# A change to a kernel

A Trainium2 kernel in Tile for eight cores. Each change is traced through the code before it is run; then its result is given, and at the end why.

## The inputs

From the reference program:

~~~python
D_MODEL = 1024
BATCH = 1
SEQ = 2048
DEPTH = 1
CHUNK = 64
Q_BLOCK = 128
EPS = 1e-6
FOX_HEADS = 8
FOX_HD = 64
FOX_W = FOX_HEADS * FOX_HD
MLA_HEADS = 8
MLA_NOPE = 64
MLA_ROPE = 32
MLA_V = 64
Q_LORA = 256
KV_LORA = 128
ROPE_THETA = 10000.0
MLA_W = MLA_HEADS * MLA_V
MIX_W = FOX_W + MLA_W
IN_SIZES = (FOX_W, FOX_W, FOX_W, FOX_HEADS, Q_LORA, KV_LORA, MLA_ROPE)
IN_COLS = int(sum(IN_SIZES))
IN_SPLITS = [int(s) for s in np.cumsum(IN_SIZES)[:-1]]
D_FF = 4 * D_MODEL
kernel_name = "hymba_fox_mla_sqrelu_block"
_drawn_inputs = setup_float32
def setup_float32(seed: int = 0) -> dict:
    key = jax.random.key(0)
    ks = jax.random.split(key, 16)
    L = DEPTH
    def w(k, shape, fan_in):
        return jax.random.normal(k, shape, jnp.float32) * fan_in ** -0.5
    def gain(k, shape):
        return 1.0 + 0.05 * jax.random.normal(k, shape, jnp.float32)
    return {
        "x": jax.random.normal(ks[0], (BATCH, SEQ, D_MODEL), jnp.float32),
        "g_mix": gain(ks[1], (L, D_MODEL)),
        "w_in": w(ks[2], (L, D_MODEL, IN_COLS), D_MODEL),
        "b_f": 3.0 + 0.5 * jax.random.normal(ks[3], (L, FOX_HEADS), jnp.float32),
        "g_q": gain(ks[4], (L, Q_LORA)),
        "w_q_up": w(ks[5], (L, Q_LORA, MLA_HEADS * (MLA_NOPE + MLA_ROPE)), Q_LORA),
        "g_kv": gain(ks[6], (L, KV_LORA)),
        "w_kv_up": w(ks[7], (L, KV_LORA, MLA_HEADS * (MLA_NOPE + MLA_V)), KV_LORA),
        "w_o": w(ks[8], (L, MIX_W, D_MODEL), MIX_W),
        "g_mlp": gain(ks[9], (L, D_MODEL)),
        "w_ff1": w(ks[10], (L, D_MODEL, D_FF), D_MODEL),
        "w_ff2": w(ks[11], (L, D_FF, D_MODEL), D_FF),
        "g_final": gain(ks[12], (D_MODEL,)),
    }
def setup_float32(seed=0):
    import zlib
    import numpy as np
    out = dict(_drawn_inputs(seed))
    spreads = {}
    factors = {'g_mix': 2.825, 'g_q': 8.0, 'g_kv': 8.0, 'g_mlp': 4.827}
    for name, (base, spread) in spreads.items():
        noise = np.random.default_rng([zlib.crc32(name.encode()), seed]).standard_normal(out[name].shape)
        drawn = base * np.exp(spread * noise) if base else spread * noise
        out[name] = __import__('jax').numpy.asarray(drawn.astype(out[name].dtype))
    for name, factor in factors.items():
        out[name] = (out[name] * factor).astype(out[name].dtype)
    return out
def setup_inputs():
    return {k: jnp.asarray(v).astype(jnp.bfloat16) for k, v in setup_float32(0).items()}
~~~

## The kernel

This version passes the check below.

~~~python
from contextlib import ExitStack
import numpy as np
import concourse.bass as bass
from concourse import mybir
from concourse.replica_groups import get_cc_xor_peer_info
F32 = mybir.dt.float32
F16 = mybir.dt.float16
BF = mybir.dt.bfloat16
ALU = mybir.AluOpType
ACT = mybir.ActivationFunctionType
AX = mybir.AxisListType
SAFE = 1e-30
GROUPS = [list(range(8))]
def input_shard_spec():
    return {}
def _consts():
    pos = np.arange(2048, dtype=np.float32)
    inv = (np.float32(10000.0) ** (-np.arange(16, dtype=np.float32) / np.float32(16))).astype(np.float32)
    ang = (pos[:, None] * inv[None, :]).astype(np.float32)
    cos, sin = np.cos(ang).astype(np.float32), np.sin(ang).astype(np.float32)
    c32 = np.concatenate([cos, cos], axis=1).T
    s32 = np.concatenate([sin, sin], axis=1).T
    csT = np.stack([np.tile(c32, (4, 1)), np.tile(s32, (4, 1))], axis=1).reshape(128, 4096)
    csR = np.concatenate([cos, cos, -sin, sin], axis=1).copy()
    ident = np.eye(128, dtype=np.float32)
    q = np.arange(128)[:, None]
    k = np.arange(128)[None, :]
    mf = np.where(k > q, -1e30, 0.0).astype(np.float32)
    mm = np.where((k // 64) > (q // 64), -1e30, 0.0).astype(np.float32)
    big = np.concatenate([ident, mf, mm], axis=1)
    a = np.arange(16) % 2 * 8 + np.arange(16) // 2
    U = (a[:, None] < a[None, :]).astype(np.float32)
    augf = np.zeros((33, 8, 2, 2, 128), np.float32)
    augf[0, :, 0], augf[1, :, 0] = -64.0, -1.0
    augf[2, :, 1], augf[3, :, 1] = 64.0, 1.0
    augf[32, :, 1] = -1.0
    augm = np.zeros((2, 8, 2, 2, 128), np.float32)
    augm[0, :, 1] = -1.0
    augm[1, :, 0, :, 0:64] = 1.0
    augm[1, :, 1, :, 64:128] = -60000.0
    augf, augm = (a.transpose(0, 2, 1, 3, 4) for a in (augf, augm))
    return csT, csR, big, U, augf.reshape(33, 4096), augm.reshape(2, 4096)
def kernel(tc, ins, outs):
    nc = tc.nc
    out = outs[0]
    csT, csR, big_np, U_np, augf_np, augm_np = _consts()
    with ExitStack() as es:
        def sb(name, bufs=1, **kw):
            return es.enter_context(tc.sbuf_pool(name=name, bufs=bufs, **kw))
        main = sb("main")
        qkp = tc.sbuf_pool(name="qk", bufs=1, side="right")
        qk = qkp.__enter__()
        ps = {
            n: es.enter_context(tc.psum_pool(name=f"ps_{n}", bufs=k)) for n, k in (("s", 2), ("g", 2), ("a", 2), ("m", 1), ("f", 1))
        }
        PE, POOL, DVE, ACTE = (getattr(mybir.EngineType, n) for n in ("PE", "Pool", "DVE", "Activation"))
        def pt(n, shape=(128, 512), dt=F32):
            return ps[n].tile(list(shape), dt, name=n)
        turn = [0]
        def pany():
            turn[0] += 1
            return pt("sga"[turn[0] % 3])
        qkf = qk.tile([128, 2, 8, 2, 128], F16, name="QKF")
        qkm = qk.tile([128, 2, 8, 2, 128], F16, name="QKM")
        QKF, QKM = (a[:].rearrange("p w r t i -> p r w t i") for a in (qkf, qkm))
        VALL = qk.tile([128, 8, 2, 2, 65], F16, name="VALL")
        FALL = main.tile([16, 128], F32, name="FALL")
        OTA = main.tile([128, 8, 128], F16, name="OTA")
        OTB = main.tile([128, 8, 128], F16, name="OTB")
        OT = [OTA, OTB]
        YA = nc.dram_tensor("ya", [8, 128, 1024], BF)
        ccs = ExitStack()
        cc = ccs.enter_context(
            tc.collective(
                replica_groups=GROUPS,
                sems=9,
                shared_outs=[qkf[0:64], qkm[0:96], VALL[:], FALL[:], OTA[:], OTB[:], YA[:, :, :]],
            )
        )
        def after(ins, dep):
            if dep is not None:
                tc.add_manual_dep(
                    ins.ins, dep.ins.name,
                    mybir.DependencyInfo(mybir.DependencyClass.Sync, mybir.DependencyReason.DATA), reason="paced load",
                )
        d_big = nc.inline_tensor(big_np.astype(mybir.dt.np(BF)), name="cbig")
        d_U = nc.inline_tensor(U_np, name="cU")
        d_csT = nc.inline_tensor(csT, name="ccsT")
        d_csR = nc.inline_tensor(csR, name="ccsR")
        d_augf = nc.inline_tensor(augf_np.astype(np.float16), name="caugf")
        d_augm = nc.inline_tensor(augm_np.astype(np.float16), name="caugm")
        p1 = tc.sbuf_pool(name="p1", bufs=1, side="right")
        p1c = p1.__enter__()
        bigc = main.tile([128, 384], BF, name="bigc")
        win = p1c.tile([128, 8, 1960], BF, name="win")
        win_d = ins["w_in"][0].rearrange("(k p) c -> p k c", p=128)
        xs = [main.tile([128, 1024], BF, name=f"x{t}") for t in range(2)]
        gall = p1c.tile([19, 128], BF, name="gall")
        warm = p1c.tile([128, 512], BF, name="warm")
        nc.vector.memset(warm[:], 0.0)
        nc.vector.memset(qkf[96:128], 0.0)
        nc.vector.memset(qkm[96:128], 0.0)
        pid = nc.scalar.partition_id()
        for t in range(2):
            nc.scalar.dma_start(out=xs[t][:], in_=ins["x"][0, bass.ds(pid * 128 + t * 1024, 128), :])
        nc.sync.dma_start(out=bigc[:], in_=d_big[:, :])
        nc.sync.dma_start(out=gall[0:8], in_=ins["g_mix"][0].rearrange("(k p) -> k p", p=128))
        nc.sync.dma_start(out=gall[8:10], in_=ins["g_q"][0].rearrange("(k p) -> k p", p=128))
        nc.sync.dma_start(out=gall[10:11], in_=ins["g_kv"][0].rearrange("(k p) -> k p", p=128))
        nc.sync.dma_start(out=gall[11:19], in_=ins["g_mlp"][0].rearrange("(k p) -> k p", p=128))
        nc.sync.dma_start(out=win[:, :, 1536:1960], in_=win_d[:, :, 1536:1960])
        csr = p1c.tile([128, 2, 64], F32, name="csr")
        cst = p1c.tile([128, 2, 2, 128], F32, name="cst")
        bf_ = main.tile([8, 1], F32, name="bf")
        bfh = main.tile([8, 1], BF, name="bfh")
        U = p1c.tile([16, 16], F32, name="U")
        gfin = main.tile([128, 1024], BF, name="gfin")
        pid_g = nc.gpsimd.partition_id()
        nc.gpsimd.dma_start(out=csr[:], in_=d_csR[:, :].rearrange("(t r) c -> r t c", t=2)[bass.ds(pid_g * 128, 128), :, :])
        nc.sync.dma_start(out=bfh[:], in_=ins["b_f"][0].rearrange("(k p) -> k p", p=1))
        for lo in (0, 256, 512, 768):
            nc.sync.dma_start(out=win[:, :, lo:lo + 256], in_=win_d[:, :, lo:lo + 256])
        nc.gpsimd.dma_start(
            out=cst[:].rearrange("p w t i -> p (w t) i"),
            in_=d_csT[:, :].rearrange("c (w r) -> c w r", w=4)[:, :, bass.ds(pid_g * 128, 128)],
        )
        wqr = p1c.tile([128, 2, 8, 96], BF, name="wqr")
        wkr = p1c.tile([128, 8, 2, 64], BF, name="wkr")
        wqn = p1c.tile([128, 2, 512], BF, name="wqn")
        wqp = p1c.tile([128, 2, 2, 256], BF, name="wqp")
        wkv = p1c.tile([128, 2, 8, 64], BF, name="wkv")
        nc.sync.dma_start(
            out=wqr[:].rearrange("p k h c -> p k (h c)"), in_=ins["w_q_up"][0].rearrange("(k p) c -> p k c", p=128)
        )
        nc.sync.dma_start(out=wkr[:].rearrange("p h w d -> p (h w d)"), in_=ins["w_kv_up"][0])
        nc.sync.dma_start(out=U[:], in_=d_U[:, :])
        nc.sync.dma_start(out=qkf[64:97].rearrange("p w r t i -> p (w r t i)"), in_=d_augf[:, :])
        for n, row in enumerate((96, 127)):
            nc.sync.dma_start(out=qkm[row:row + 1].rearrange("p w r t i -> p (w r t i)"), in_=d_augm[n:n + 1, :])
        nc.sync.dma_start(out=win[:, :, 1024:1536], in_=win_d[:, :, 1024:1536])
        idb = bigc[:, 0:128]
        maskf = bigc[:, 128:256]
        maskm = bigc[:, 256:384]
        id16 = main.tile([128, 128], F16, name="id16")
        gT = main.tile([128, 19], F32, name="gT")
        gm, glat, gml = gT[:, 0:8], gT[:, 8:11], gT[:, 11:19]
        mhalf = main.tile([128, 2], F32, name="mhalf")
        one = main.tile([128, 1], F16, name="one")
        ones16 = p1c.tile([16, 128], F32, name="ones16")
        sV = p1c.tile([128, 8, 2, 2, 65], F16, name="sV")
        wA = sb("wA")
        wo = wA.tile([128, 8, 1024], BF, name="wo")
        W1 = [wA.tile([128, 8, 1024], BF, name=f"W1_{c}") for c in range(3)]
        junk = p1c.tile([128, 1024], BF, name="junk")
        def rms(ss, n):
            r = main.tile([128, n], F32, name="rstd", bufs=4)
            nc.gpsimd.tensor_scalar(out=r[:], in0=ss[:], scalar1=1e-6, scalar2=None, op0=ALU.add)
            nc.gpsimd.tensor_tensor(out=r[:], in0=r[:], in1=mhalf[:, 0:n], op=ALU.pow)
            return r
        front = ExitStack()
        front.enter_context(tc.manual_schedule(engines={PE, POOL, DVE, ACTE}))
        wp = pt("a")
        for i in range(10):
            nc.tensor.matmul(wp[:], warm[:, 0:128], warm[:], start=True, stop=True)
        nc.gpsimd.memset(mhalf[:], -0.5)
        nc.gpsimd.memset(ones16[:], 1.0)
        nc.gpsimd.memset(one[:], 1.0)
        nc.gpsimd.memset(sV[:, :, :, :, 64:65], 1.0)
        nc.vector.tensor_copy(id16[:], idb)
        nc.scalar.preload_act_table_set("natural_log_exp_and_others")
        hT = p1c.tile([128, 8, 2, 128], F16, name="hT")
        gp = pt("m", (128, 19), BF)
        nc.tensor.transpose(gp[:], gall[:], bigc[0:19, 0:19])
        for i in range(2):
            nc.tensor.matmul(wp[:], warm[:, 0:128], warm[:], start=True, stop=True)
        for t in range(2):
            ss = main.tile([128, 1], F32, name="ss", bufs=4)
            nc.scalar.activation(junk[:], xs[t][:], ACT.Square, scale=1.0 / 32, accum_out=ss[:])
            r = rms(ss, 1)
            dr = p1c.tile([128, 128], F16, name="dr", bufs=2)
            nc.vector.tensor_scalar(out=dr[:], in0=idb, scalar1=r[:, 0:1], scalar2=None, op0=ALU.mult)
            if t == 0:
                nc.vector.tensor_copy(gT[:], gp[:])
            for e in range(2):
                tp = pt("sg"[e], (128, 4, 128))
                for k in range(4):
                    nc.tensor.matmul(
                        tp[:, k, :], xs[t][:, (e * 4 + k) * 128:(e * 4 + k + 1) * 128], dr[:], start=True, stop=True
                    )
                nc.vector.tensor_tensor(
                    out=hT[:, e * 4:e * 4 + 4, t, :], in0=tp[:],
                    in1=gm[:, e * 4:e * 4 + 4].unsqueeze(2).to_broadcast([128, 4, 128]), op=ALU.mult,
                )
        def hTk(k):
            return hT[:, k].rearrange("p t i -> p (t i)")
        latT = p1c.tile([128, 3, 2, 128], F16, name="latT")
        krT = p1c.tile([128, 2, 128], F16, name="krT")
        z = p1c.tile([8, 256], F32, name="z")
        lns = []
        def latents(t):
            pl = pt("a")
            for k in range(8):
                nc.tensor.matmul(pl[:, 0:424], hT[:, k, t, :], win[:, k, 1536:1960], start=(k == 0), stop=(k == 7))
            ss = main.tile([128, 2], F32, name="ss2", bufs=2)
            nc.scalar.activation(junk[:, 0:256], pl[:, 8:264], ACT.Square, scale=1.0 / 16, accum_out=ss[:, 0:1])
            nc.scalar.activation(
                junk[:, 256:384], pl[:, 264:392], ACT.Square, scale=float(128 ** -0.5), accum_out=ss[:, 1:2]
            )
            r = rms(ss, 2)
            ln = p1c.tile([128, 424], F16, name="ln", bufs=2)
            t1 = p1c.tile([128, 32], F32, name="t1", bufs=2)
            t2 = p1c.tile([128, 32], F32, name="t2", bufs=2)
            nc.vector.tensor_copy(ln[:, 416:424], pl[:, 0:8])
            nc.vector.tensor_tensor(out=t1[:], in0=pl[:, 392:424], in1=csr[:, t, 0:32], op=ALU.mult)
            nc.vector.tensor_tensor(out=t2[:, 0:16], in0=pl[:, 408:424], in1=csr[:, t, 32:48], op=ALU.mult)
            nc.vector.tensor_tensor(out=t2[:, 16:32], in0=pl[:, 392:408], in1=csr[:, t, 48:64], op=ALU.mult)
            nc.vector.tensor_tensor(out=ln[:, 384:416], in0=t1[:], in1=t2[:], op=ALU.add)
            nc.vector.tensor_scalar(out=ln[:, 0:256], in0=pl[:, 8:264], scalar1=r[:, 0:1], scalar2=None, op0=ALU.mult)
            nc.vector.tensor_scalar(out=ln[:, 256:384], in0=pl[:, 264:392], scalar1=r[:, 1:2], scalar2=None, op0=ALU.mult)
            lns.append(ln)
        def latents_T(t):
            ln = lns[t]
            tp = pt("f", (128, 4, 128), F16)
            nc.tensor.transpose(tp[0:40, 3, :], ln[:, 384:424], id16[:])
            for k in range(3):
                nc.tensor.transpose(tp[:, k, :], ln[:, k * 128:(k + 1) * 128], id16[:])
            nc.vector.tensor_scalar(
                out=z[:, t * 128:(t + 1) * 128], in0=tp[32:40, 3, :], scalar1=bf_[:, 0:1], scalar2=None, op0=ALU.add
            )
            nc.vector.tensor_copy(krT[64:96, t, :], tp[0:32, 3, :])
            nc.vector.tensor_tensor(
                out=latT[:, :, t, :], in0=tp[:, 0:3, :], in1=glat.unsqueeze(2).to_broadcast([128, 3, 128]), op=ALU.mult
            )
        def latk(k):
            return latT[:, k].rearrange("p t i -> p (t i)")
        sF = p1c.tile([64, 8, 512], F16, name="sF")
        def foxqk(w, cp):
            pq = pany()
            for j in range(2):
                lo = w * 512 + (cp * 2 + j) * 128
                for k in range(8):
                    nc.tensor.matmul(
                        pq[:, j * 256:(j + 1) * 256], win[:, k, lo:lo + 128], hTk(k), start=(k == 0), stop=(k == 7)
                    )
            pv = pq[:].rearrange("p (j f) -> p j f", j=2)
            dst = sF[:, cp * 4:cp * 4 + 4, w * 256:(w + 1) * 256].rearrange("p (j e) f -> p j e f", e=2)
            nc.scalar.copy(dst[:, :, 0, :], pv[0:64])
            nc.vector.tensor_copy(dst[:, :, 1, :], pv[64:128])
        def send_qk(dst, rows, src, w, sem):
            inc = cc.remote_dma_broadcast_einops(
                dst[0:rows, w].rearrange("p r t i -> p r (t i)"), src[0:rows, :, w * 256:(w + 1) * 256],
                remote_sem=cc.sems[sem], rearrange="R p S f -> S p R f",
            )
            cc.wait_inc(cc.sems[sem], inc, acquire=[dst[0:rows, w]])
        def tok(b):
            return b % 8, b // 8
        SC = (0.125, float(96 ** -0.5))
        order = [(hd, b) for hd in range(2) for b in range(8)]
        order += [(0, 8), (0, 9), (1, 8), (0, 10), (1, 9), (0, 11), (1, 10), (0, 12), (1, 11), (0, 13), (1, 12), (0, 14),
                  (0, 15), (1, 13), (1, 14), (1, 15)]
        m16s, mxs, PTs, avs, o_sb = {}, {}, {}, {}, {}
        def s_unit(i, c, redo=False):
            hd, b = order[i]
            QK = QKF if hd == 0 else QKM
            K = 128 if hd == 0 else 127
            R, t = tok(b)
            q = QK[0:K, R, 0, t, :]
            nch = b // 4 + 1
            if c == 0:
                m16s[i] = main.tile([128, 1], F16, name="m16r" if redo else "m16", bufs=2 if redo else 8)
                if nch > 1:
                    mxs[i] = main.tile([128, 4], F32, name="mxr" if redo else "mx", bufs=2 if redo else 8)
            n = min(4, b + 1 - c * 4)
            Rc, tc_ = tok(c * 4)
            s = pt("s")
            last = c == nch - 1
            if hd == 0:
                nc.tensor.matmul(
                    s[:, 0:n * 128], q, QK[0:K, Rc:Rc + n, 1, tc_, :], start=True, stop=not last, skip_group_check=True
                )
                if last:
                    nc.tensor.matmul(
                        s[:, (n - 1) * 128:n * 128], idb, maskf, start=False, stop=True, skip_group_check=True
                    )
            else:
                m = n - 1 if last else n
                if m:
                    nc.tensor.matmul(s[:, 0:m * 128], q, QK[0:K, Rc:Rc + m, 1, tc_, :], start=True, stop=True)
                if last:
                    nc.tensor.matmul(
                        s[:, m * 128:n * 128], QK[:, R, 0, t, :], QK[:, R, 1, t, :], start=True, stop=True
                    )
            dst = m16s[i][:, 0:1] if nch == 1 else mxs[i][:, c:c + 1]
            nc.vector.tensor_reduce(out=dst, in_=s[:, 0:n * 128], axis=AX.X, op=ALU.max)
            if last and nch > 1:
                nc.vector.tensor_reduce(out=m16s[i][:, 0:1], in_=mxs[i][:, 0:nch], axis=AX.X, op=ALU.max)
        near = {}
        def near_scores(b0):
            m = near[b0] = main.tile([128, 4], F16, name="near", bufs=2)
            for e in range(2):
                s = pt("s")
                for j in range(2):
                    b = b0 + e * 2 + j
                    R, t = tok(b)
                    q = QKF[:, R, 0, t, :]
                    Rp, tp = tok(max(b - 1, 0))
                    for n, (Rk, tk, diag) in enumerate(((Rp, tp, b == 0), (R, t, True))):
                        o = s[:, j * 256 + n * 128:j * 256 + n * 128 + 128]
                        nc.tensor.matmul(o, q, QKF[:, Rk, 1, tk, :], start=True, stop=not diag, skip_group_check=True)
                        if diag:
                            nc.tensor.matmul(o, idb, maskf, start=False, stop=True, skip_group_check=True)
                nc.vector.tensor_reduce(
                    out=m[:, e * 2:e * 2 + 2], in_=s[:].rearrange("p (j k) -> p j k", j=2), axis=AX.X, op=ALU.max
                )
        def near_rows(b0):
            R0, t = tok(b0)
            tp = pt("m", (1, 4, 128), F16)
            for j in range(4):
                nc.tensor.transpose(tp[:, j, :], near[b0][:, j:j + 1], id16[:])
            nc.vector.tensor_copy(QKF[96:97, R0:R0 + 4, 0, t, :], tp[:])
        units = [(i, g) for i, (hd, b) in enumerate(order) for g in range(b // 4 + 1)]
        first = {}
        for u, (i, g) in enumerate(units):
            first.setdefault(i, u)
        latents(0)
        latents(1)
        nc.vector.tensor_copy(bf_[:], bfh[:])
        foxqk(0, 0)
        latents_T(0)
        for k in range(2):
            pr = wqp[:, k].rearrange("p w (h c) -> p w h c", c=32)
            nc.vector.tensor_copy(pr[:, 0], wqr[:, k, :, 64:96])
            nc.vector.tensor_scalar(
                out=pr[:, 1, :, 0:16], in0=wqr[:, k, :, 80:96], scalar1=-1.0, scalar2=None, op0=ALU.mult
            )
            nc.vector.tensor_copy(pr[:, 1, :, 16:32], wqr[:, k, :, 64:80])
        foxqk(0, 1)
        latents_T(1)
        az = p1c.tile([8, 256], F32, name="az")
        lf = p1c.tile([8, 256], F32, name="lf")
        nc.vector.scalar_tensor_tensor(out=az[:], in0=z[:], scalar=-1.0, in1=z[:], op0=ALU.mult, op1=ALU.max)
        nc.scalar.activation(az[:], az[:], ACT.Exp, scale=-1.0)
        nc.scalar.activation(az[:], az[:], ACT.Ln, bias=1.0)
        nc.vector.scalar_tensor_tensor(out=lf[:], in0=z[:], scalar=0.0, in1=az[:], op0=ALU.min, op1=ALU.subtract)
        nc.gpsimd.tensor_copy(wkv[:, 1], wkr[:, :, 1])
        for k in range(2):
            nc.gpsimd.tensor_copy(wqn[:, k].rearrange("p (h c) -> p h c", c=64), wqr[:, k, :, 0:64])
        nc.gpsimd.tensor_copy(wkv[:, 0], wkr[:, :, 0])
        inc = cc.remote_dma_broadcast_einops(
            FALL[:], lf[:], remote_sem=cc.sems[0], rearrange="R S (t i) -> S (R t) i", sizes={"t": 2}
        )
        cc.wait_inc(cc.sems[0], inc, acquire=[FALL[:]])
        sM = p1c.tile([128, 8, 512], F16, name="sM")
        nc.gpsimd.tensor_copy(
            sM[64:96, :, 256:512], krT[64:96].rearrange("p t i -> p (t i)").unsqueeze(1).to_broadcast([32, 8, 256])
        )
        send_qk(qkf, 64, sF, 0, 1)
        foxqk(1, 0)
        foxqk(1, 1)
        send_qk(qkf, 64, sF, 1, 7)
        cs = p1c.tile([16, 128], F32, name="cs")
        def cum():
            nc.vector.tensor_tensor_scan(
                out=cs[:], data0=ones16[:], data1=FALL[:], initial=0.0, op0=ALU.mult, op1=ALU.add
            )
        def forget_rows():
            po = pt("m", (128, 1))
            nc.tensor.matmul(po[0:16, :], U[:], cs[:, 127:128], start=True, stop=True)
            off = main.tile([16, 1], F32, name="off")
            nc.vector.tensor_copy(off[:], po[0:16, :])
            nc.vector.tensor_scalar(out=cs[:], in0=cs[:], scalar1=off[:, 0:1], scalar2=8.0, op0=ALU.add, op1=ALU.mult)
            cp_ = p1c.tile([16, 2, 128], F16, name="cp")
            nc.vector.tensor_scalar(out=cp_[:, 0, :], in0=cs[:], scalar1=1.0 / 64, scalar2=None, op0=ALU.mult)
            nc.vector.scalar_tensor_tensor(
                out=cp_[:, 1, :], in0=cp_[:, 0, :], scalar=-64.0, in1=cs[:], op0=ALU.mult, op1=ALU.add
            )
            for w in range(2):
                for row, side in ((64 + w, 1), (66 + w, 0)):
                    (nc.sync if w else nc.scalar).dma_start(
                        out=qkf[row:row + 1, side].rearrange("p r t i -> p (r t) i"),
                        in_=cp_[:, w, :],
                    )
        for t in range(2):
            pv = pany()
            for k in range(8):
                nc.tensor.matmul(pv[:], hT[:, k, t, :], win[:, k, 1024:1536], start=(k == 0), stop=(k == 7))
            if t == 0:
                cum()
            nc.scalar.copy(sV[:, :, 0, t, 0:64], pv[:].rearrange("p (h d) -> p h d", d=64))
            pv = pany()
            nc.tensor.matmul(pv[:], latT[:, 2, t, :], wkv[:, 1].rearrange("p h d -> p (h d)"), start=True, stop=True)
            if t == 0:
                forget_rows()
            nc.scalar.copy(sV[:, :, 1, t, 0:64], pv[:].rearrange("p (h d) -> p h d", d=64))
        inc = cc.remote_dma_broadcast_einops(
            VALL[:].rearrange("p r w t i -> p r (w t i)"),
            sV[:].rearrange("p r w t i -> p r (w t i)"),
            remote_sem=cc.sems[3],
            rearrange="R p S f -> S p R f",
        )
        cc.wait_inc(cc.sems[3], inc, acquire=[VALL[:]])
        def rope(c):
            pq = pany()
            for w in range(2):
                for k in range(2):
                    nc.tensor.matmul(
                        pq[:, w * 256:(w + 1) * 256], wqp[:, k, w, c * 128:(c + 1) * 128], latk(k),
                        start=(k == 0), stop=(k == 1),
                    )
            tab = p1c.tile([128, 2, 256], F32, name="tab", bufs=2)
            nc.vector.tensor_tensor(
                out=tab[:], in0=pq[:].rearrange("p (w f) -> p w f", w=2), in1=cst[:].rearrange("p w t i -> p w (t i)"),
                op=ALU.mult,
            )
            qr = p1c.tile([128, 256], F16, name="qr", bufs=2)
            nc.vector.tensor_tensor(out=qr[:], in0=tab[:, 0], in1=tab[:, 1], op=ALU.add)
            for j in range(4):
                nc.vector.tensor_copy(sM[64:96, c * 4 + j, 0:256], qr[j * 32:(j + 1) * 32])
        rope(0)
        near_scores(0)
        rope(1)
        near_rows(0)
        for src in range(2):
            if src == 1:
                send_qk(qkm, 96, sM, 0, 2)
            for cp in range(2):
                pk = pany()
                for j in range(2):
                    c = cp * 2 + j
                    o = pk[:, j * 256:(j + 1) * 256]
                    if src == 0:
                        for k in range(2):
                            nc.tensor.matmul(o, wqn[:, k, c * 128:(c + 1) * 128], latk(k), start=(k == 0), stop=(k == 1))
                    else:
                        wk = wkv[:, 0, c * 2:c * 2 + 2].rearrange("p h d -> p (h d)")
                        nc.tensor.matmul(o, wk, latk(2), start=True, stop=True)
                pv = pk[:].rearrange("p (j f) -> p j f", j=2)
                dst = sM[0:64, cp * 4:cp * 4 + 4, src * 256:(src + 1) * 256].rearrange("p (j e) f -> p j e f", e=2)
                nc.scalar.copy(dst[:, :, 0, :], pv[0:64])
                if cp == 0 and src == 0:
                    nc.scalar.copy(dst[:, :, 1, :], pv[64:128])
                else:
                    nc.vector.tensor_copy(dst[:, :, 1, :], pv[64:128])
        send_qk(qkm, 96, sM, 1, 8)
        front.close()
        p1.__exit__(None, None, None)
        wB = sb("wB", reuse_waits="tile")
        W1.append(wB.tile([128, 8, 1024], BF, name="W1_3"))
        W2 = [wB.tile([128, 8, 1024], BF, name=f"W2_{c}") for c in range(3)]
        gate = main.tile([1, 8], F16, name="gate")
        paced = [nc.gpsimd.tensor_copy(gate[:], VALL[0:1, 0, 0, 0, 0:8])] * 3
        def load(o, i):
            dma = nc.sync.dma_start(out=o, in_=i)
            after(dma, paced[-3])
            paced.append(dma)
        wo_d = ins["w_o"][0].rearrange("(a r d) c -> a d r c", a=2, d=64)
        w1_d = ins["w_ff1"][0].rearrange("(k p) f -> p k f", p=128)
        w2_d = ins["w_ff2"][0].rearrange("(k p) c -> p k c", p=128)
        for a in range(2):
            for r in range(0, 8, 4):
                load(wo[a * 64:(a + 1) * 64, r:r + 4], wo_d[a, :, r:r + 4])
        for c in range(4):
            for k in range(0, 8, 2):
                load(W1[c][:, k:k + 2], w1_d[:, k:k + 2, c * 1024:(c + 1) * 1024])
        for c in range(3):
            for k in range(0, 8, 2):
                load(W2[c][:, k:k + 2], w2_d[:, c * 8 + k:c * 8 + k + 2, :])
        load(gfin[:], ins["g_final"][:].partition_broadcast(128))
        att = sb("att", reuse_waits="tile")
        sO = [att.tile([128, 8, 128], F16, name=f"sO{t}") for t in range(2)]
        recs = att.tile([128, 2, 16], F32, name="recs")
        nsafe = att.tile([1, 3], mybir.dt.int32, name="nsafe")
        h2T = [att.tile([128, 8, 128], F16, name=f"h2T{t}") for t in range(2)]
        jk = att.tile([128, 1024], BF, name="jk")
        x1 = [att.tile([128, 1024], F32, name=f"x1_{t}") for t in range(2)]
        def m_unit(i):
            hd, b = order[i]
            R, t = tok(b)
            tp = pt("m", (1, 128), F16)
            nc.tensor.transpose(tp[:], m16s[i][:], id16[:])
            nc.scalar.copy((QKF if hd == 0 else QKM)[96:97, R, 0, t, :], tp[:])
        def g_unit(i, g):
            hd, b = order[i]
            QK = QKF if hd == 0 else QKM
            R, t = tok(b)
            K = 128 if hd == 0 else 127
            q = QK[0:K, R, 0, t, :]
            n = min(4, b + 1 - g * 4)
            big = pt("g")
            for j in range(n):
                kb = g * 4 + j
                Rj, tj = tok(kb)
                o = big[:, j * 128:(j + 1) * 128]
                diag = kb == b
                if diag and hd == 1:
                    nc.tensor.matmul(o, QK[:, R, 1, t, :], QK[:, R, 0, t, :], start=True, stop=True)
                else:
                    nc.tensor.matmul(o, QK[0:K, Rj, 1, tj, :], q, start=True, stop=not diag)
                    if diag:
                        nc.tensor.matmul(o, maskf, idb, start=False, stop=True)
            PT = PTs[i, g] = qk.tile([128, 512], BF, name="PT", bufs=6)
            nc.scalar.activation(PT[:, 0:n * 128], big[:, 0:n * 128], ACT.Exp, scale=SC[hd])
        def a_unit(i, g):
            hd, b = order[i]
            R, t = tok(b)
            n = min(4, b + 1 - g * 4)
            j0, b0 = b % 4, b - b % 4
            if g == 0 and j0 == 0:
                avs[hd, b0] = pt("a", (128, 4, 65))
            av = avs[hd, b0]
            PT = PTs.pop((i, g))
            for j in range(n):
                kb = g * 4 + j
                Rj, tj = tok(kb)
                nc.tensor.matmul(
                    av[:, j0, :], PT[:, j * 128:(j + 1) * 128], VALL[:, Rj, hd, tj, :], start=(kb == 0), stop=(kb == b),
                    skip_group_check=True,
                )
            if b == b0 + 3 and g == b // 4:
                a_out(hd, b0, av)
        def a_out(hd, b0, av):
            rec = recs[:, hd, b0:b0 + 4]
            nc.vector.reciprocal(rec, av[:, :, 64])
            if b0 not in o_sb:
                o_sb[b0] = att.tile([128, 4, 128], F16, name="o", bufs=3)
            nc.vector.tensor_tensor(
                out=o_sb[b0][:, :, hd * 64:(hd + 1) * 64], in0=av[:, :, 0:64],
                in1=rec.unsqueeze(2).to_broadcast([128, 4, 64]), op=ALU.mult,
            )
        spans = ((0, 8), (8, 12), (12, 16))
        oks = {}
        def check(n):
            b0, b1 = spans[n]
            low = att.tile([128, 1], F32, name="low", bufs=2)
            oks[n] = att.tile([128, 1], F16, name="ok", bufs=2)
            nc.vector.tensor_reduce(out=low[:], in_=recs[:, 0, b0:b1], axis=AX.X, op=ALU.min)
            nc.vector.tensor_scalar(out=oks[n][:], in0=low[:], scalar1=SAFE, scalar2=None, op0=ALU.is_ge)
        def count(n):
            p = pt("m", (1, 1))
            nc.tensor.matmul(p[:], oks[n][:], one[:], start=True, stop=True)
            nc.vector.tensor_copy(nsafe[:, n:n + 1], p[:])
        def guard(n):
            b0, b1 = spans[n]
            R0, t = tok(b0)
            v = nc.values_load(nsafe[0:1, n:n + 1], engines=[PE, ACTE, DVE])
            with tc.If(v < 128):
                nc.vector.memset(QKF[96:97, R0:R0 + b1 - b0, 0, t, :], 0.0)
                for c0 in range(b0, b1, 4):
                    redo(c0)
        def redo(b0):
            R0, t = tok(b0)
            for b in range(b0, b0 + 4):
                i = order.index((0, b))
                for c in range(b // 4 + 1):
                    s_unit(i, c, True)
                m_unit(i)
            av = pt("f", (128, 4, 65))
            for kb in range(b0 + 4):
                Rk, tk = tok(kb)
                j0 = max(0, kb - b0)
                big = pt("s")
                nc.tensor.matmul(
                    big[:, j0 * 128:512], QKF[:, Rk, 1, tk, :], QKF[:, R0 + j0:R0 + 4, 0, t, :], start=True,
                    stop=kb < b0, skip_group_check=True,
                )
                if kb >= b0:
                    nc.tensor.matmul(
                        big[:, j0 * 128:(j0 + 1) * 128], maskf, idb, start=False, stop=True, skip_group_check=True
                    )
                nc.scalar.activation(jk[:, j0 * 128:512], big[:, j0 * 128:512], ACT.Exp, scale=SC[0])
                for j in range(j0, 4):
                    nc.tensor.matmul(
                        av[:, j, :], jk[:, j * 128:(j + 1) * 128], VALL[:, Rk, 0, tk, :], start=kb == 0, stop=kb == b0 + j,
                        skip_group_check=True,
                    )
            a_out(0, b0, av)
        def o_unit(b0):
            tp = pt("f", (128, 4, 128), F16)
            for j in range(4):
                nc.tensor.transpose(tp[:, j, :], o_sb[b0][:, j, :], id16[:])
            R, t = tok(b0)
            nc.vector.tensor_copy(sO[t][:, R:R + 4, :], tp[:])
        u2 = att.tile([128, 32, 128], BF, name="u2")
        def exchange_o(t):
            inc = cc.remote_dma_broadcast_einops(
                OT[t][:], sO[t][:], remote_sem=cc.sems[4 + t], rearrange="R p S f -> S p R f"
            )
            cc.wait_inc(cc.sems[4 + t], inc, acquire=[OT[t][:]])
        def proj_o(t, c):
            p = pt("s" if t else "f")
            for r in range(8):
                nc.tensor.matmul(p[:], OT[t][:, r, :], wo[:, r, c * 512:(c + 1) * 512], start=(r == 0), stop=(r == 7))
            nc.vector.tensor_tensor(
                out=x1[t][:, c * 512:(c + 1) * 512], in0=p[:], in1=xs[t][:, c * 512:(c + 1) * 512], op=ALU.add
            )
            if c == 0:
                return
            ss = main.tile([128, 1], F32, name="ss", bufs=4)
            nc.scalar.activation(jk[:], x1[t][:], ACT.Square, scale=1.0 / 32, accum_out=ss[:])
            r = rms(ss, 1)
            h2[t] = att.tile([128, 1024], F16, name="h2", bufs=1)
            nc.vector.tensor_scalar(out=h2[t][:], in0=x1[t][:], scalar1=r[:, 0:1], scalar2=None, op0=ALU.mult)
        h2 = {}
        def h2_T(t):
            tp = pt("f", (128, 8, 128), F16)
            for k in range(8):
                nc.tensor.transpose(tp[:, k, :], h2[t][:, k * 128:(k + 1) * 128], id16[:])
            nc.vector.tensor_tensor(
                out=h2T[t][:], in0=tp[:], in1=gml.unsqueeze(2).to_broadcast([128, 8, 128]), op=ALU.mult
            )
        def ff1(t, f0, n, p):
            for j in range(n):
                f = f0 + j
                for k in range(8):
                    nc.tensor.matmul(
                        p[:, j * 128:(j + 1) * 128], W1[f // 8][:, k, (f % 8) * 128:(f % 8 + 1) * 128], h2T[t][:, k, :],
                        start=(k == 0), stop=(k == 7),
                    )
            r = att.tile([128, 512], F16, name="r", bufs=2)
            if t == 0 and f0 % 4 == 0:
                nc.vector.tensor_scalar(
                    out=r[:, 0:n * 128], in0=p[:, 0:n * 128], scalar1=0.0, scalar2=None, op0=ALU.max
                )
            else:
                nc.scalar.activation(r[:, 0:n * 128], p[:, 0:n * 128], ACT.Relu)
            nc.gpsimd.tensor_tensor(
                out=u2[:, f0:f0 + n, :].rearrange("p a b -> p (a b)"), in0=r[:, 0:n * 128], in1=r[:, 0:n * 128],
                op=ALU.mult,
            )
        def ff2_new(t):
            return dict(ss=main.tile([128, 4], F32, name="ssf", bufs=2), xg=att.tile([128, 1024], F32, name="xg"), n=0)
        def ff2(p, lo, w, f0=0, f1=32):
            for f in range(f0, f1):
                nc.tensor.matmul(
                    p[:, 0:w], u2[:, f, :], W2[f // 8][:, f % 8, lo:lo + w], start=(f == 0), stop=(f == 31),
                    skip_group_check=True,
                )
        def ff2_out(t, p, lo, w, st):
            xc = x1[t][:, lo:lo + w]
            nc.vector.tensor_tensor(out=xc, in0=p[:, 0:w], in1=xc, op=ALU.add)
            n = st["n"]
            nc.scalar.activation(jk[:, 0:w], xc, ACT.Square, scale=1.0 / 32, accum_out=st["ss"][:, n:n + 1])
            st["n"] = n + 1
            if lo + w < 1024:
                nc.vector.tensor_tensor(out=st["xg"][:, lo:lo + w], in0=xc, in1=gfin[:, lo:lo + w], op=ALU.mult)
            else:
                st["last"] = lo
        def finish(t, st):
            ss = main.tile([128, 1], F32, name="ss", bufs=4)
            nc.vector.tensor_reduce(out=ss[:], in_=st["ss"][:, 0:st["n"]], axis=AX.X, op=ALU.add)
            r = rms(ss, 1)
            y = att.tile([128, 1024], BF, name="y", bufs=1)
            lo = st["last"]
            nc.scalar.mul(y[:, 0:256], st["xg"][:, 0:256], r[:, 0:1])
            nc.vector.tensor_scalar(
                out=y[:, 256:lo], in0=st["xg"][:, 256:lo], scalar1=r[:, 0:1], scalar2=None, op0=ALU.mult
            )
            nc.vector.scalar_tensor_tensor(
                out=y[:, lo:], in0=x1[t][:, lo:], scalar=r[:, 0:1], in1=gfin[:, lo:], op0=ALU.mult, op1=ALU.mult
            )
            rows = out[0, t * 1024:(t + 1) * 1024, :].rearrange("(r p) f -> p r f", p=128)
            if t == 0:
                inc = cc.remote_dma_broadcast_einops(
                    YA[:, :, :].rearrange("r p f -> p r f"), y[:], remote_sem=cc.sems[6], repeat="R p f -> S p R f"
                )
                cc.wait_inc(cc.sems[6], inc, acquire=[YA[:, :, :]])
                nc.sync.dma_start(out=rows.rearrange("p r f -> r p f"), in_=YA[:, :, :])
                return
            nc.sync.dma_start(out=rows[:, 0, :], in_=y[:])
            got = W1[0]
            near, far = range(1, 4), range(4, 8)
            for arm in tc.SwitchCoreId([POOL]):
                rank = arm.logical % 8
                routes = {
                    r: get_cc_xor_peer_info(arm.logical - rank + r, r, node_id_4=arm.node_id_4) for r in range(1, 8)
                }
                if rank:
                    to = routes[rank]
                    c2.remote_dma(
                        got[:, rank, :], y[:], remote_sem=c2.sems[0 if rank in near else 1], pid=to.peer_pid,
                        routing_id=to.peer_routing_id, dma_engine_mask=to.peer_dma_mask,
                    )
                else:
                    c2.wait_entry_barrier(synchronizes=[got[:]])
                    for n, rs in enumerate((near, far)):
                        c2.wait_inc(
                            c2.sems[n], sum(bin(routes[r].peer_dma_mask).count("1") for r in rs),
                            acquire=[got[:, rs[0]:rs[-1] + 1, :]],
                        )
            for rs in (near, far):
                nc.sync.dma_start(out=rows[:, rs[0]:rs[-1] + 1, :], in_=got[:, rs[0]:rs[-1] + 1, :])
        back = ExitStack()
        back.enter_context(tc.manual_schedule(engines={PE}))
        LEAD, MLEAD, LAG = 7, 2, 2
        fill = {}
        def at(u, what):
            fill.setdefault(u, []).append(what)
        def send_a():
            o_unit(0)
            o_unit(4)
            exchange_o(0)
        def done(hd, b):
            i = order.index((hd, b))
            return first[i] + b // 4 + LAG
        su = [u for u in range(len(units)) if order[units[u][0]][0]]
        mi = [i for i in range(len(order)) if order[i][0]]
        for b0 in (4, 8, 12):
            u = first[order.index((0, b0))]
            at(max(0, u - 5), lambda b0=b0: near_scores(b0))
            at(max(1, u - 3), lambda b0=b0: near_rows(b0))
        for n, (b0, b1) in enumerate(spans):
            u = done(0, b1 - 1)
            at(u, lambda n=n: check(n))
            at(u + 3, lambda n=n: count(n))
            at(u + 7, lambda n=n: guard(n))
        u = done(1, 7)
        at(u + 1, send_a)
        at(u + 10, lambda: proj_o(0, 0))
        at(u + 12, lambda: proj_o(0, 1))
        at(u + 18, lambda: h2_T(0))
        for n in range(16):
            at(u + 20 + 2 * n, lambda n=n: ff1(0, 2 * n, 2, pt("f")))
        at(done(1, 11) + 2, lambda: o_unit(8))
        for u in range(len(units) + LAG):
            while su and su[0] <= u + LEAD:
                s_unit(*units[su.pop(0)])
            while mi and first[mi[0]] <= u + MLEAD:
                m_unit(mi.pop(0))
            if u < len(units):
                g_unit(*units[u])
            if u >= LAG:
                a_unit(*units[u - LAG])
            for what in fill.pop(u, ()):
                what()
        o_unit(12)
        exchange_o(1)
        qkp.__exit__(None, None, None)
        late = sb("late", side="right", reuse_waits="tile")
        W2.append(late.tile([128, 8, 1024], BF, name="W2_3"))
        for k in range(0, 8, 2):
            load(W2[3][:, k:k + 2], w2_d[:, 24 + k:24 + k + 2, :])
        for u in sorted(fill):
            for what in fill[u]:
                what()
        st0 = ff2_new(0)
        pa, pb = pt("g"), pt("a")
        ff2(pa, 0, 512, 0, 24)
        proj_o(1, 0)
        proj_o(1, 1)
        ff2(pb, 512, 512, 0, 24)
        h2_T(1)
        ff2(pa, 0, 512, 24, 32)
        ff2_out(0, pa, 0, 512, st0)
        ff2(pb, 512, 512, 24, 32)
        ff2_out(0, pb, 512, 512, st0)
        finish(0, st0)
        for f0 in range(0, 32, 4):
            ff1(1, f0, 4, pany())
        ccs.close()
        with tc.collective(replica_groups=GROUPS, sems=2, shared_outs=[W1[0][:]]) as c2:
            st1 = ff2_new(1)
            for lo, w in ((0, 512), (512, 256), (768, 256)):
                p = pany()
                ff2(p, lo, w)
                ff2_out(1, p, lo, w, st1)
            finish(1, st1)
        back.close()
~~~

## The check

Each version is built for the chip and then run in the instruction-level simulator with its race detector on. The run must end, and the outputs must be finite and agree with the reference within bounds. A version can fail by a data race, a semaphore race, a deadlock, NaN or inf, wrong values, a read of memory that it has not written, or a refusal by the build. The simulator fills memory that was never written with NaN and refuses most reads of bytes that still belong to an earlier tile. Tile gives a tile its slot at its first write; tiles of one tag take their slots in the order in which the code first writes them, while other ready work may be reordered; a deadlock over slots is found when the kernel is built.

## Change 1, to the kernel above

~~~diff
--- before.py
+++ after.py
@@ -369,29 +369,72 @@
             off = main.tile([16, 1], F32, name="off")
             nc.vector.tensor_copy(off[:], po[0:16, :])
             nc.vector.tensor_scalar(out=cs[:], in0=cs[:], scalar1=off[:, 0:1], scalar2=8.0, op0=ALU.add, op1=ALU.mult)
-            cp_ = p1c.tile([16, 2, 128], F16, name="cp")
-            nc.vector.tensor_scalar(out=cp_[:, 0, :], in0=cs[:], scalar1=1.0 / 64, scalar2=None, op0=ALU.mult)
+            cp_ = p1c.tile([64, 128], F16, name="cp")
+            nc.vector.tensor_scalar(out=cp_[0:16], in0=cs[:], scalar1=1.0 / 64, scalar2=None, op0=ALU.mult)
             nc.vector.scalar_tensor_tensor(
-                out=cp_[:, 1, :], in0=cp_[:, 0, :], scalar=-64.0, in1=cs[:], op0=ALU.mult, op1=ALU.add
-            )
+                out=cp_[32:48], in0=cp_[0:16], scalar=-64.0, in1=cs[:], op0=ALU.mult, op1=ALU.add
+            )
+            for row, side in ((64, 1), (66, 0)):
+                nc.sync.dma_start(
+                    out=qkf[row:row + 2, side].rearrange("p r t i -> p (r t) i"),
+                    in_=cp_[:].rearrange("(w a) i -> w a i", w=2)[:, 0:16, :],
+                )
+        def rope_mm(c):
+            pq = pany()
             for w in range(2):
-                for row, side in ((64 + w, 1), (66 + w, 0)):
-                    (nc.sync if w else nc.scalar).dma_start(
-                        out=qkf[row:row + 1, side].rearrange("p r t i -> p (r t) i"),
-                        in_=cp_[:, w, :],
-                    )
-        for t in range(2):
+                for k in range(2):
+                    nc.tensor.matmul(
+                        pq[:, w * 256:(w + 1) * 256], wqp[:, k, w, c * 128:(c + 1) * 128], latk(k),
+                        start=(k == 0), stop=(k == 1),
+                    )
+            return pq
+        def rope_out(c, pq):
+            tab = p1c.tile([128, 2, 256], F32, name="tab", bufs=2)
+            nc.vector.tensor_tensor(
+                out=tab[:], in0=pq[:].rearrange("p (w f) -> p w f", w=2), in1=cst[:].rearrange("p w t i -> p w (t i)"),
+                op=ALU.mult,
+            )
+            qr = p1c.tile([128, 256], F16, name="qr", bufs=2)
+            nc.vector.tensor_tensor(out=qr[:], in0=tab[:, 0], in1=tab[:, 1], op=ALU.add)
+            for j in range(4):
+                nc.vector.tensor_copy(sM[64:96, c * 4 + j, 0:256], qr[j * 32:(j + 1) * 32])
+        def nope_mm(src, cp):
+            pk = pany()
+            for j in range(2):
+                c = cp * 2 + j
+                o = pk[:, j * 256:(j + 1) * 256]
+                if src == 0:
+                    for k in range(2):
+                        nc.tensor.matmul(o, wqn[:, k, c * 128:(c + 1) * 128], latk(k), start=(k == 0), stop=(k == 1))
+                else:
+                    wk = wkv[:, 0, c * 2:c * 2 + 2].rearrange("p h d -> p (h d)")
+                    nc.tensor.matmul(o, wk, latk(2), start=True, stop=True)
+            return pk
+        def nope_out(src, cp, pk):
+            pv = pk[:].rearrange("p (j f) -> p j f", j=2)
+            dst = sM[0:64, cp * 4:cp * 4 + 4, src * 256:(src + 1) * 256].rearrange("p (j e) f -> p j e f", e=2)
+            nc.scalar.copy(dst[:, :, 0, :], pv[0:64])
+            if src == 0:
+                nc.scalar.copy(dst[:, :, 1, :], pv[64:128])
+            else:
+                nc.vector.tensor_copy(dst[:, :, 1, :], pv[64:128])
+        def v_fox(t):
             pv = pany()
             for k in range(8):
                 nc.tensor.matmul(pv[:], hT[:, k, t, :], win[:, k, 1024:1536], start=(k == 0), stop=(k == 7))
-            if t == 0:
-                cum()
             nc.scalar.copy(sV[:, :, 0, t, 0:64], pv[:].rearrange("p (h d) -> p h d", d=64))
+        def v_mla(t):
             pv = pany()
             nc.tensor.matmul(pv[:], latT[:, 2, t, :], wkv[:, 1].rearrange("p h d -> p (h d)"), start=True, stop=True)
-            if t == 0:
-                forget_rows()
             nc.scalar.copy(sV[:, :, 1, t, 0:64], pv[:].rearrange("p (h d) -> p h d", d=64))
+        v_fox(0)
+        cum()
+        v_mla(0)
+        forget_rows()
+        pr = [rope_mm(c) for c in range(2)]
+        rope_out(0, pr[0])
+        v_fox(1)
+        v_mla(1)
         inc = cc.remote_dma_broadcast_einops(
             VALL[:].rearrange("p r w t i -> p r (w t i)"),
             sV[:].rearrange("p r w t i -> p r (w t i)"),
@@ -399,48 +442,16 @@
             rearrange="R p S f -> S p R f",
         )
         cc.wait_inc(cc.sems[3], inc, acquire=[VALL[:]])
-        def rope(c):
-            pq = pany()
-            for w in range(2):
-                for k in range(2):
-                    nc.tensor.matmul(
-                        pq[:, w * 256:(w + 1) * 256], wqp[:, k, w, c * 128:(c + 1) * 128], latk(k),
-                        start=(k == 0), stop=(k == 1),
-                    )
-            tab = p1c.tile([128, 2, 256], F32, name="tab", bufs=2)
-            nc.vector.tensor_tensor(
-                out=tab[:], in0=pq[:].rearrange("p (w f) -> p w f", w=2), in1=cst[:].rearrange("p w t i -> p w (t i)"),
-                op=ALU.mult,
-            )
-            qr = p1c.tile([128, 256], F16, name="qr", bufs=2)
-            nc.vector.tensor_tensor(out=qr[:], in0=tab[:, 0], in1=tab[:, 1], op=ALU.add)
-            for j in range(4):
-                nc.vector.tensor_copy(sM[64:96, c * 4 + j, 0:256], qr[j * 32:(j + 1) * 32])
-        rope(0)
+        rope_out(1, pr[1])
+        pq = [nope_mm(0, c) for c in range(2)]
+        for c in range(2):
+            nope_out(0, c, pq[c])
+        send_qk(qkm, 96, sM, 0, 2)
         near_scores(0)
-        rope(1)
+        pk = [nope_mm(1, c) for c in range(2)]
         near_rows(0)
-        for src in range(2):
-            if src == 1:
-                send_qk(qkm, 96, sM, 0, 2)
-            for cp in range(2):
-                pk = pany()
-                for j in range(2):
-                    c = cp * 2 + j
-                    o = pk[:, j * 256:(j + 1) * 256]
-                    if src == 0:
-                        for k in range(2):
-                            nc.tensor.matmul(o, wqn[:, k, c * 128:(c + 1) * 128], latk(k), start=(k == 0), stop=(k == 1))
-                    else:
-                        wk = wkv[:, 0, c * 2:c * 2 + 2].rearrange("p h d -> p (h d)")
-                        nc.tensor.matmul(o, wk, latk(2), start=True, stop=True)
-                pv = pk[:].rearrange("p (j f) -> p j f", j=2)
-                dst = sM[0:64, cp * 4:cp * 4 + 4, src * 256:(src + 1) * 256].rearrange("p (j e) f -> p j e f", e=2)
-                nc.scalar.copy(dst[:, :, 0, :], pv[0:64])
-                if cp == 0 and src == 0:
-                    nc.scalar.copy(dst[:, :, 1, :], pv[64:128])
-                else:
-                    nc.vector.tensor_copy(dst[:, :, 1, :], pv[64:128])
+        for c in range(2):
+            nope_out(1, c, pk[c])
         send_qk(qkm, 96, sM, 1, 8)
         front.close()
         p1.__exit__(None, None, None)
~~~

### Trace

1. The diff in order.
 - `cp_` goes from `[16, 2, 128]` to `[64, 128]` F16 (tag "cp", pool p1c). Its two halves are now at partitions 0:16 and 32:48.
 - Four row DMAs on sync and scalar become two on sync, each writing two rows of `qkf`.
 - `rope` is split into `rope_mm`/`rope_out`, and the key/query projection into `nope_mm`/`nope_out`. For src 0, cp 1 the odd-head copy moves from vector to scalar.
 - V is split into `v_fox`/`v_mla`, with `rope_mm` and `rope_out(0)` between t = 0 and t = 1.
 - `send_qk(qkm, 96, sM, 0, 2)` moves before `near_scores(0)`. `near_rows(0)` now follows the second pair of `nope_mm`.

2. PSUM tags under the new order. `pany` counts from 1 over "sga". The four `foxqk` calls take g, a, s, g. Then `v_fox(0)` = a, `v_mla(0)` = s, `rope_mm(0)` = g, `rope_mm(1)` = a, `v_fox(1)` = s, `v_mla(1)` = g, `nope_mm(0,0)` = a, `nope_mm(0,1)` = s, two direct s tiles in `near_scores`, `nope_mm(1,0)` = g, `nope_mm(1,1)` = a. Each tag has two slots.

3. Can a matmul wait on a slot whose reader stands behind it?
 - `nope_mm(0,0)` needs the `v_fox(0)` slot, read by an earlier scalar copy.
 - The first near tile needs the `v_fox(1)` slot, read before it. The second needs `nope_mm(0,1)`'s slot, read by `nope_out(0,1)`, which is written earlier and depends only on that matmul.
 - `nope_mm(1,1)` needs `rope_mm(1)`'s slot, read by `rope_out(1)`, also earlier.
 No reader waits for a later matmul, so there is no cycle over these slots.

4. Is `sM` complete at the moved send? It reads partitions 0:96, columns 0:256. `rope_out(0)` and `rope_out(1)` write 64:96 for heads 0–3 and 4–7. `nope_out(0,0)` and `nope_out(0,1)` write 0:64 for heads 0–3 and 4–7, even and odd. All precede the send. The src 1 copies write columns 256:512, which are disjoint from it. The second send still follows those copies and the `krT` copy. Semaphores 2 and 8 keep one sender call and one wait each. This closes.

5. `sV` at its send: `v_fox` and `v_mla` for t = 0 and t = 1 write every head and both w, and the ones column is set earlier by the memset. `VALL` keeps semaphore 3. `cum()` still follows the `FALL` acquire, and `forget_rows` still follows `cum`. `po` on tag m is read into `off` before `near_rows` takes m.

6. New vector operands. `scalar_tensor_tensor(out=cp_[32:48], in0=cp_[0:16], ..., in1=cs[:])` has both SBUF inputs starting in quadrant 0, which meets the Trainium skill's page on VectorE. The output starts at partition 32, a quadrant boundary. The values are unchanged: high part cs/64, then the remainder cs − 64·high. The moved scalar copy reads `pv[64:128]` of PSUM and writes F16 in SBUF, the same form as the cp 0 copy.

7. The destination of the new DMAs. For (64, 1), `qkf[64:66, 1]` viewed as `p (r t) i` is [2, 16, 128] with partitions in dim 0 only. Row 64 receives the high part and row 65 the remainder. For (66, 0), rows 66 and 67 get the same pair. The old loop gave rows 64 + w side 1 and 66 + w side 0, so the intended contents agree.

8. The source is `cp_[:].rearrange("(w a) i -> w a i", w=2)[:, 0:16, :]`. Its shape is [2, 16, 128]. Dim 0 steps 32 partitions, dim 1 steps one partition with count 16, and dim 2 runs along the row. Flat indexing would give partitions 0–15 and then 32–47, exactly the rows written; 16–31 are never named. Does the machine read it so?

9. The Trainium skill's DMA page says that an SBUF-side pattern whose non-leading dim steps whole partitions builds and runs but mis-addresses: the partition comes from dim 0 alone, and later steps are applied inside that partition's row. The destination here is a plain slice, so that page's exception for a destination walked through a shape register does not apply to this source.

10. Trips under that rule. A row of `cp_` is 128 × 2 = 256 bytes. For w = 0, a = 0 the read is partition 0, bytes 0–255: correct. For a = 1 it is partition 0, bytes 256–511, past the row. For a = 15 it is bytes 3840–4095. For w = 1 the same happens on partition 32. So 15 of 16 token blocks in each row come from whatever lies after `cp_` in those two partitions. The old source `cp_[:, w, :]` put its 16 partitions in dim 0 and had no such dim.

11. What lies there? The code gives no addresses. Other p1c tiles can follow, some not yet written at that point: `tab` and `qr` get their first write only in `rope_out`, after `forget_rows`. Nothing makes those bytes the cumulative forget values. Tile's dependencies name `cp_`, so nothing orders this read against a neighbour's writer either.

12. The consequence. Rows 64–67 of `qkf` carry the forget terms into every FoX score, at K = 128, and into `near_scores`. Stray bytes there would give an unwritten read or, if finite, wrong decays.

13. Removed waits: the scalar queue loses two DMAs. Both new ones are on sync after `win`, `U` and the constant loads, and Tile orders the overwrite of the constant rows 64–67. No fault here.

14. Weighing. Slots, sends, semaphores and vector operands close. The one open place is the source of the two `cp_` DMAs, and it is met on every schedule if the simulator follows the chip's addressing. A simulator indexing flatly would read the right rows, and the printed lines do not settle that. Likeliest is a failed read past the `cp_` row into unwritten or foreign bytes, with wrong values the next candidate.

Verdict before the run: it reads memory that it has not written, or goes out of bounds (chance of passing: 42 in 100).

### Result

The version read memory that it had not written, or went out of bounds.

~~~text
concourse.bass_interp.WorkerFailure: Worker process crashed during simulation: 3 (exit code 1), 4 (exit code 1), 5 (exit code 1), 6 (exit code 1), 7 (exit code 1), 8 (exit code 1)
Worker 3 raised ValueError: cp_441: access pattern [[4096, 2], [1, 2048]] at element offset 0, with 2-byte elements, spans bytes [0, 4096) of each partition, counted from the tensor's first byte there, but the tensor's bytes there are [0, 256). On trn2 a run past the end does not wrap into the next partition: it lands on whatever is allocated after the tensor in the same one. Keep the access inside the tensor, or allocate one tensor that covers the whole range
(The other workers' errors are in this exception's `raised`, and on stderr.)
~~~

## Trying a fix

Steps 8 to 10 found this fault. For `cp_441`, `[[4096, 2], [1, 2048]]` is the two-half source with its 16 partitions folded into the row: bytes [0, 4096) against the tensor's [0, 256). Each half needs its own DMA with those partitions in dim 0.

~~~diff
--- before.py
+++ after.py
@@ -375,9 +375,10 @@
                 out=cp_[32:48], in0=cp_[0:16], scalar=-64.0, in1=cs[:], op0=ALU.mult, op1=ALU.add
             )
-            for row, side in ((64, 1), (66, 0)):
-                nc.sync.dma_start(
-                    out=qkf[row:row + 2, side].rearrange("p r t i -> p (r t) i"),
-                    in_=cp_[:].rearrange("(w a) i -> w a i", w=2)[:, 0:16, :],
-                )
+            for w in range(2):
+                for row, side in ((64 + w, 1), (66 + w, 0)):
+                    nc.sync.dma_start(
+                        out=qkf[row:row + 1, side].rearrange("p r t i -> p (r t) i"),
+                        in_=cp_[w * 32:w * 32 + 16, :],
+                    )
         def rope_mm(c):
             pq = pany()
~~~

Each source is now 16 partitions of one 256-byte row, from partition 0 or 32, and each destination is one row of 16 blocks, the shapes of the passing kernel. The four DMAs stay on sync, off the scalar queue, and `cp_` keeps its size. The remaining risk is a second fault in the reordered projections that the crash hid; the PSUM slots and the moved `qkm` send close when recounted, so it weighs little. Chance of passing: 90 in 100.

The patched version passed the check.

The run confirms that the four one-row DMAs pass together with the reordered projections; the patched version was not run on a chip. The patch cures the fault: every source now names only the partitions and bytes that `cp_` owns. It gives up the merging of four DMAs into two, but keeps them off the scalar queue and leaves the rest of the change in place.

## Why change 1 failed

The rule that decides the case is in the Trainium skill's DMA page: an SBUF-side pattern takes its partition from dim 0 alone, and later dims are steps inside that partition's row. Before the change, `in_=cp_[:, w, :]` kept all 16 partitions in dim 0 and so met it. By that page the merged read would build and run on a chip, and 15 of 16 blocks of each forget row would be filled from bytes past the row of `cp_`.

The trace in hindsight. The verdict before the run was right. Steps 8 to 10 decided it and hold: the pattern's dims, the rule on dim 0, and the byte counts.

The result settles step 14's doubt whether the simulator indexes flatly: it refuses by extent. The refusal does not depend on which tiles step 11 places after `cp_`. The slot order of steps 2 and 3 and the moved send of step 4 stand unchanged in the patched version.

To carry over. For an SBUF-side DMA pattern, such as a rearranged view that folds several row DMAs into one, check that only dim 0 steps partitions and that the later dims stay within the tensor's row. A destination walked through a shape register is exempt from the first check.
